# A change to a kernel

A Trainium2 kernel in Tile. Each change is traced through the code before it is run; then its result is given, and at the end why.

## The inputs

From the reference program:

~~~python
D_MODEL = 1024
BATCH = 1
SEQ = 512
DEPTH = 1
N_META = 16
EPS = 1e-6
DA_HEADS = 4
DA_HEAD_DIM = 64
DA_V_DIM = 2 * DA_HEAD_DIM
DA_WIDTH = DA_HEADS * DA_V_DIM
ROPE_THETA = 500000.0
ROPE_DIM = DA_HEAD_DIM // 4
Q_BLOCK = 128
GLA_HEADS = 4
GLA_DK = 64
GLA_DV = 128
GLA_WIDTH = GLA_HEADS * GLA_DV
GLA_GATE_RANK = 16
GLA_TAU = 16.0
GLA_CHUNK = 64
MIX_WIDTH = DA_WIDTH + GLA_WIDTH
IN_SIZES = (DA_HEADS * 2 * DA_HEAD_DIM, DA_HEADS * 2 * DA_HEAD_DIM, DA_WIDTH, GLA_HEADS * GLA_DK, GLA_HEADS * GLA_DK, GLA_WIDTH, GLA_WIDTH, GLA_GATE_RANK, GLA_GATE_RANK)
IN_WIDTH = sum(IN_SIZES)
PEER_HEADS = 8
PEER_NKEYS = 128
PEER_EXPERTS = PEER_NKEYS * PEER_NKEYS
PEER_KEY_DIM = 128
PEER_TOPK = 16
PEER_BLOCK = 256
POOL_WINDOWS = (2, 4, 8, 16)
N_POOL_GROUPS = 4
D_POOL = D_MODEL // 2
POOL_GROUP = D_POOL // N_POOL_GROUPS
N_HEADS = 8
D_LAT = D_MODEL // 8
N_IDX_HEADS = 8
D_IDX = 32
INDEX_SCALE = (N_IDX_HEADS ** -0.5) * (D_IDX ** -0.5)
ATTN_SCALE = D_LAT ** -0.5
def setup_inputs(seed=0):
    out = dict(first_inputs(seed))
    for name, value in second_inputs(seed + 1).items():
        if name != "x":
            out[name + "_2"] = value
    return out
def setup_inputs(seed=0):
    import zlib
    import numpy as np
    out = dict(_drawn_inputs(seed))
    spreads = {}
    factors = {'gla_norm_w': 2.697, 'b_gate_2': 8.0, 'kv_norm_g_2': 3.579}
    for name, (base, spread) in spreads.items():
        noise = np.random.default_rng([zlib.crc32(name.encode()), seed]).standard_normal(out[name].shape)
        drawn = base * np.exp(spread * noise) if base else spread * noise
        out[name] = jnp.asarray(drawn.astype(out[name].dtype))
    for name, factor in factors.items():
        out[name] = (out[name] * factor).astype(out[name].dtype)
    return out
~~~

## The kernel

This version passes the check below. Parts that the changes do not touch are left out, as marked.

~~~python
from contextlib import ExitStack, contextmanager
import numpy as np
import concourse.bass as bass
import concourse.tile as tile
from concourse import mybir
F32 = mybir.dt.float32
F32R = mybir.dt.float32r
I32 = mybir.dt.int32
U32 = mybir.dt.uint32
BF16 = mybir.dt.bfloat16
F16 = mybir.dt.float16
AF = mybir.ActivationFunctionType
ALU = mybir.AluOpType
AX = mybir.AxisListType
P = 128
D = 1024
S = 512
M = 16
T = S + M
# ... lines 20 to 25 stand in the diff
DA_H, DA_D, DA_V = 4, 64, 128
GLA_SUB = 32
NSUB = P // GLA_SUB
TAU = 16.0
PH, PK, PTOP = 8, 128, 16
ND = 3
ASIDE = (2, 3)
TAIL = (2, 0, 1)
GT = 32
GI = 4
GN = 8
GSCALE = 4096.0
UB = 3
# ... lines 39 to 79 left out
def row_broadcast(ap, n):
    return bass.AP(tensor=ap.tensor, offset=ap.offset, ap=[[0, P], [1, n]])
class Weights:
    def __init__(self, tc, chunks, ahead=2):
        self.tc = tc
        self.nc = tc.nc
        self.chunks = chunks
        self.raw = {}
        self.parts = {}
        self.n_dma = 0
        self.n_split = 0
        self.i = 0
        self.limit = 0
# ... lines 93 to 102 stand in the diff
    def dma(self, upto):
        while self.n_dma < min(upto, self.limit):
            name, nk, ncol, srcs = self.chunks[self.n_dma]
            t = self.raw_pool.tile([P, CW], F32, name="wraw", tag="wraw")
            v = t[:, 0:nk * ncol].rearrange("p (k c) -> p k c", k=nk)
            for k0, n, c0, nc_, src in srcs:
                self.nc.sync.dma_start(out=v[:, k0:k0 + n, c0:c0 + nc_], in_=src)
            self.raw[self.n_dma] = t
            self.n_dma += 1
    def split(self, upto):
        while self.n_split < min(upto, self.limit):
            i = self.n_split
            self.dma(i + 1)
            name, nk, ncol, srcs = self.chunks[i]
            n = nk * ncol
            raw = self.raw.pop(i)
            hi = self.hi_pool.tile([P, CW], F32R, name="whi", tag="whi")
            lo = self.lo_pool.tile([P, CW], F32R, name="wlo", tag="wlo")
            self.nc.scalar.copy(hi[:, 0:n], raw[:, 0:n])
            self.nc.vector.tensor_tensor(out=lo[:, 0:n], in0=raw[:, 0:n], in1=hi[:, 0:n].bitcast(F32), op=ALU.subtract)
            self.parts[i] = tuple(x[:, 0:n].rearrange("p (k c) -> p k c", k=nk) for x in (hi, lo))
            self.n_split += 1
    def next(self, name):
# ... lines 126 to 128 left out
        self.split(i + 1)
        self.dma(i + self.ahead + 1)
        self.split(i + 2)
# ... lines 132 to 134 left out
def cols(w, c0, n, k0=0, nk=None):
    nk = nk or w.shape[0] // P
    return w[k0 * P:(k0 + nk) * P, c0:c0 + n].rearrange("(k p) c -> p k c", p=P)
class Kernel:
    def __init__(self, ctx, tc, a, chunks):
        self.ctx, self.tc, self.nc, self.a = ctx, tc, tc.nc, a
        nc = self.nc
        self.const = ctx.enter_context(tc.tile_pool(name="const", bufs=1, reuse_waits="tile"))
        self.small = ctx.enter_context(tc.tile_pool(name="small", bufs=4, reuse_waits="tile"))
        self.xT = ctx.enter_context(tc.tile_pool(name="xT", bufs=1, reuse_waits="tile"))
        self.hold = ctx.enter_context(tc.tile_pool(name="hold", bufs=1, reuse_waits="tile"))
        self.ws = Weights(tc, chunks)
    def load_const(self, name, shape):
        t = self.const.tile(shape, F32, name=name)
# ... lines 149 to 151 left out
        return self.pool(name, bufs, space=bass.MemoryType.PSUM, **kw)
    @contextmanager
    def banks(self, p, a, b):
        with ExitStack() as st:
            self.ps_p = st.enter_context(self.psum("ps_p", p)) if p else None
            self.ps_a = st.enter_context(self.psum("ps_a", a)) if a else None
            self.ps_b = st.enter_context(self.psum("ps_b", b)) if b else None
            yield
    def pbank(self):
        return self.ps_p.tile([P, 512], F32, name="pp", tag="pp") if self.ps_p else self.bank()
# ... lines 162 to 165 left out
    def mm3(self, out, wh, wl, xh, xl, start, stop):
        mm = self.nc.tensor.matmul
        mm(out, lhsT=wh, rhs=xh, start=start, stop=False)
        mm(out, lhsT=wh, rhs=xl, start=False, stop=False)
        mm(out, lhsT=wl, rhs=xh, start=False, stop=stop)
    def split(self, hi, lo, src):
        self.nc.scalar.copy(hi, src)
        self.nc.vector.tensor_tensor(out=lo, in0=src, in1=hi.bitcast(F32), op=ALU.subtract)
    def rs_tile(self, name, n, dt=F32):
        return self.small.tile([P, 5], dt, name=name)[:, 0:n]
    def rstd(self, ss, n, width):
        ms = self.rs_tile("rs_ms", n)
        self.nc.vector.tensor_scalar(out=ms, in0=ss, scalar1=1.0 / width, scalar2=EPS, op0=ALU.mult, op1=ALU.add)
        return self.rsqrt(ms, n)
    def rsqrt(self, ms, n):
# ... lines 181 to 183 left out
        nc.vector.tensor_scalar(out=y.bitcast(I32), in0=bits, scalar1=-1.0, scalar2=float(0x5F3759DF), op0=ALU.mult, op1=ALU.add)
        nc.vector.tensor_scalar(out=nh, in0=ms, scalar1=-0.5, scalar2=None, op0=ALU.mult)
        for _ in range(3):
# ... lines 187 to 191 left out
            nc.vector.scalar_tensor_tensor(out=y, in0=t, scalar=1.5, in1=y, op0=ALU.add, op1=ALU.mult)
        return y
    @contextmanager
    def scratch(self):
        with self.tc.tile_pool(name="scr", bufs=2, reuse_waits="tile") as self.scr:
            yield
    def row_gain(self, name, tag="gain"):
        t = self.scr.tile([P, D], F32, name=tag, tag=tag, bufs=1)
        ap = self.a[name]
        self.nc.sync.dma_start(out=t, in_=row_broadcast(ap, D))
        return t
    def xt_tiles(self):
        hi = self.xT.tile([P, KD, T], F32R, name="xt_hi", tag="xt_hi")
        lo = self.xT.tile([P, KD, T], F32R, name="xt_lo", tag="xt_lo")
        return hi, lo
    def transpose_split(self, src, rows, hi, lo, col):
        nc = self.nc
        for g, part in enumerate(src):
            ps = self.bank()
            for j in range(4):
                nc.tensor.transpose(ps[:, j * P:j * P + rows], part[:rows, j * P:(j + 1) * P], self.ident[:rows, :rows])
            pv = ps.rearrange("p (j c) -> p j c", j=4)[:, :, 0:rows]
            self.split(hi[:, 4 * g:4 * g + 4, col:col + rows], lo[:, 4 * g:4 * g + 4, col:col + rows], pv)
    def normed(self, out, ap, rows, gain, aside=False):
        nc = self.nc
        if aside:
            nc.gpsimd.tensor_tensor(out=out, in0=ap, in1=gain[:rows], op=ALU.mult)
        ss = self.small.tile([P, 1], F32, name="ss")
        if rows < P:
            nc.vector.memset(ss, 1.0)
        junk = self.scr.tile([P, D], BF16, name="junk", tag="junk", bufs=1)
        nc.scalar.activation(junk[:rows], ap, AF.Square, accum_out=ss[:rows])
        r = self.rstd(ss, 1, D)
        if aside:
            nc.scalar.activation(out, out, AF.Copy, scale=r[:rows])
        else:
            nc.vector.scalar_tensor_tensor(out=out, in0=ap, scalar=r[:rows], in1=gain[:rows], op0=ALU.mult, op1=ALU.mult)
    def norm_T(self, ap, rows, gain, hi, lo, col, keep=None, aside=False):
        xs = self.scr.tile([P, D], F32, name="xs", tag="xs", bufs=2) if keep is None else keep
        self.normed(xs[:rows], ap, rows, gain, aside)
        self.transpose_split([xs[:, 0:512], xs[:, 512:D]], rows, hi, lo, col)
    def square_sum(self, ap, out):
        junk = self.scr.tile([P, D], BF16, name="junk", tag="junk", bufs=1)
        self.nc.scalar.activation(junk, ap, AF.Square, accum_out=out)
    def norm_twice(self, b, g1, g2, eng):
        nc = self.nc
        h = self.hb(b)
        hg = self.scr.tile([P, D], F32, name="hg", bufs=2)
# ... lines 240 to 244 left out
        nc.vector.tensor_scalar(out=ms[:, 0:1], in0=ss[:, 0:1], scalar1=1.0 / D, scalar2=EPS, op0=ALU.mult, op1=ALU.add)
        nc.vector.reciprocal(out=inv, in_=ms[:, 0:1])
        nc.vector.tensor_scalar(out=ms[:, 1:2], in0=ss[:, 1:2], scalar1=inv, scalar2=1.0 / D, op0=ALU.mult, op1=ALU.mult)
        nc.vector.tensor_scalar(out=ms[:, 1:2], in0=ms[:, 1:2], scalar1=EPS, scalar2=None, op0=ALU.add)
# ... lines 249 to 251 left out
        xs = self.scr.tile([P, D], F32, name="xs", tag="xs", bufs=2)
# ... lines 253 to 255 left out
    def norm_meta(self, name, gain, hi, lo, tag, bufs):
        t = self.scr.tile([P, D], F32, name=tag, tag=tag, bufs=bufs)[:M]
        self.nc.sync.dma_start(out=t, in_=self.a[name])
        self.norm_T(t, M, gain, hi, lo, 0)
    def proj_T(self, wh, wl, m, hi, lo, put, rows=P, full=True):
        c0 = m * P
        for t0, t1 in full if isinstance(full, tuple) else HALVES if full else ((M, T),):
            ps = self.pbank()[:rows, 0:t1 - t0]
            for k in range(KD):
                self.mm3(ps, wh[:, k, c0:c0 + rows], wl[:, k, c0:c0 + rows], hi[:, k, t0:t1], lo[:, k, t0:t1], k == 0, k == KD - 1)
            put(ps, t0, t1)
    def proj_copy(self, w, m, hi, lo, out, scale=None, rows=P, full=True):
        o = M if out.shape[-1] == S else 0
        def put(ps, t0, t1):
            if scale is None:
                self.nc.scalar.copy(out[:rows, t0 - o:t1 - o], ps)
            else:
                self.nc.scalar.activation(out[:rows, t0 - o:t1 - o], ps, AF.Copy, scale=scale)
        self.proj_T(w[0], w[1], m, hi, lo, put, rows, full)
    def token_blocks(self):
# ... lines 276 to 281 stand in the diff
        for wh, wl in parts:
            for k in range(wh.shape[1]):
                self.mm3(ps, hi[:, i, t0:t0 + rows], lo[:, i, t0:t0 + rows], wh[:, k, 0:n], wl[:, k, 0:n], i == 0, i == total - 1)
                i += 1
        return ps
    def load(self, b):
        self.nc.sync.dma_start(out=self.h[:, b, :], in_=self.a["x"][0, b * P:(b + 1) * P, :])
    def hb(self, b, half=None):
        return self.h[:, b, :] if half is None else self.h[:, b, half * 512:(half + 1) * 512]
    def mix1(self, st):
        nc, a, ws = self.nc, self.a, self.ws
        with self.banks(2, 2, 2), ExitStack() as left:
# ... lines 294 to 300 stand in the diff
                    for b in range(NB):
                        if b + 1 < NB:
                            self.load(b + 1)
                        self.norm_T(self.hb(b), P, gain, hi, lo, M + b * P, aside=b in ASIDE)
                        if b == 0:
                            self.norm_meta("meta_tokens", gain, hi, lo, "meta", 1)
# ... lines 307 to 333 stand in the diff
                    for i, c in enumerate((0.8, 0.5)):
                        nc.vector.tensor_scalar(out=gains[:, i, :], in0=gains[:, i, :], scalar1=c, scalar2=None, op0=ALU.mult)
                    pads = [p1.tile([P, 4, 32], F32, name=f"pad{i}") for i in range(2)]
                    for t in pads:
                        nc.gpsimd.memset(t, 0.0)
                    for b in range(NB):
                        self.head_norms(p3, mixg[:, b, :], gains[:, 1, :])
                    rows = []
                    for b in range(NB):
# ... lines 343 to 355 stand in the diff
                w1 = [ws.next("w_out"), ws.next("w_out")]
                with self.scratch():
                    gain = self.row_gain("ln2_w")
                    for b in range(NB):
                        self.add_rows(w1, mh, ml, b, 1)
                        if b == NB - 1:
                            right.close()
                            self.pe_base = self.base_stack.enter_context(self.pool("pe_base", side="right"))
                            self.hn = self.pe_base.tile([P, D], F32, name="hn")
                        self.norm_T(self.hb(b), P, gain, *self.xt, M + b * P, self.hn if b == NB - 1 else None)
    def add_rows(self, parts, hi, lo, b, half):
        hv = self.hb(b, half)
        self.nc.vector.tensor_tensor(out=hv, in0=self.proj_rows(parts, hi, lo, b + 1), in1=hv, op=ALU.add)
# ... lines 369 to 391 stand in the diff
                nc.sync.dma_start(out=w[d * 16:(d + 1) * 16, :], in_=a["gla_gate_w2_" + nm][0])
                bias = q1.tile([P, 2], F32, name="w2b" + nm)
                nc.sync.dma_start(out=bias, in_=a["gla_gate_b_" + nm][0].rearrange("(c p) -> p c", p=P))
                for pr in range(2):
                    ps = self.bank2()
                    for h in range(2):
                        nc.tensor.matmul(ps[:, h, 0:HALF], lhsT=w[:, pr * P:(pr + 1) * P], rhs=zT[:, h * HALF:(h + 1) * HALF], start=True, stop=True)
                    nc.scalar.activation(z[:, 2 * d + pr].rearrange("p (a b) -> p a b", a=2), ps[:, :, 0:HALF], AF.Identity, bias=bias[:, pr:pr + 1])
            nc.scalar.activation(e, z, AF.Abs)
            nc.scalar.activation(e, e, AF.Exp, scale=-1.0)
            nc.scalar.activation(e, e, AF.Ln, bias=1.0)
            for d in range(2):
                for pr in range(2):
                    i = 2 * d + pr
                    nc.vector.scalar_tensor_tensor(out=z[:, i], in0=z[:, i], scalar=0.0, in1=e[:, i], op0=ALU.min, op1=ALU.subtract)
                    c = self.cum[d][pr]
# ... lines 408 to 414 stand in the diff
            self.proj_copy(w, pr, hi, lo, self.gqT[:, pr], scale=0.125)
        w = ws.next("gk")
        for pr in range(2):
            self.proj_copy(w, pr, hi, lo, self.gkT[:, pr])
        self.gv = p1.tile([P, 5, 512], F32, name="gv")
        for c in range(2):
            w = ws.next("gv")
            for b, (_, n) in enumerate(self.token_blocks()):
                nc.scalar.copy(self.gv[:n, b, 256 * c:256 * c + 256], self.proj_rows([w], hi, lo, b, 256))
    def da_qk(self, q1, q2, hi, lo):
        nc, a, ws = self.nc, self.a, self.ws
        rope_c = q1.tile([P, T], F32, name="rope_c")
        rope_s = q1.tile([P, T], F32, name="rope_s")
# ... lines 428 to 450 stand in the diff
        for c in range(2):
            w = ws.next("dv")
            cs = slice(256 * c, 256 * c + 256)
            for b in range(NB):
                nc.scalar.copy(self.dv[:, b, cs], self.proj_rows([w], hi, lo, b + 1, 256))
            m = q2.tile([M, 256], F32, name="dvmeta", bufs=1)
            nc.scalar.copy(m, self.proj_rows([w], hi, lo, 0, 256))
# ... lines 458 to 473 stand in the diff
            nc.sync.dma_start(out=v[:, i, :], in_=row_broadcast(a["da_lambda_" + nm], DA_D))
        pr = pool.tile([P, 2, DA_D], F32, name="lamp")
        for i in range(2):
            nc.vector.tensor_tensor(out=pr[:, i, :], in0=v[:, 2 * i, :], in1=v[:, 2 * i + 1, :], op=ALU.mult)
# ... lines 478 to 490 stand in the diff
            den = self.small.tile([P, 2], F32, name="da_den")
# ... lines 492 to 500 stand in the diff
                nc.vector.tensor_reduce(out=nm[:, c:c + 1], in_=sv, axis=AX.XY, op=ALU.max)
                nc.vector.tensor_scalar(out=nm[:, c:c + 1], in0=nm[:, c:c + 1], scalar1=-0.125, scalar2=None, op0=ALU.mult)
                pt = p2.tile([P, T], F32, name=f"prob{c}")
                nc.scalar.activation(pt.rearrange("p (a b) -> p a b", a=2), sv, AF.Exp, bias=nm[:, c:c + 1], scale=0.125,
                                     accum_out=den[:, c:c + 1])
                pr.append(pt)
            r = self.small.tile([P, 2], F32, name="da_r")
            nc.vector.reciprocal(out=r, in_=den)
            nc.vector.tensor_tensor(out=r[:, 1:2], in0=r[:, 1:2], in1=self.nlam, op=ALU.mult)
            nc.gpsimd.tensor_tensor(out=pr[1], in0=pr[1], in1=r[:, 1:2].to_broadcast([P, T]), op=ALU.mult)
            nc.vector.scalar_tensor_tensor(out=pr[0], in0=pr[0], scalar=r[:, 0:1], in1=pr[1], op0=ALU.mult, op1=ALU.add)
            nc.gpsimd.tensor_copy(out=pad[:, h, 0:M], in_=pr[0][:, 0:M])
            ps = self.bank()
# ... lines 514 to 520 stand in the diff
        po = self.bank()
        nc.tensor.matmul(po, lhsT=aTm, rhs=self.dvm, start=True, stop=False)
        for h in range(DA_H):
            hs = slice(h * P, (h + 1) * P)
            for j in range(4):
                nc.tensor.matmul(po[:, hs], lhsT=aT[:, h, j, :], rhs=dv[:, j, hs], start=False, stop=h == 3 and j == 3)
        nc.scalar.copy(mix, po)
    def gla_pair(self, p, w, pr, mix):
        nc = self.nc
        SC = 1.0 / TAU
        G, NS = GLA_SUB, S // GLA_SUB
        gq, gk, gv = self.gqT[:, pr, :], self.gkT[:, pr, :], self.gv
        cum = [self.cum[d][pr] for d in range(2)]
        mids = p.tile([P, 2, NS], F32, name="mids")
        ref = p.tile([P, 2, NB], F32, name="bref")
        qd, qo, kd = [], [], []
        for d in range(2):
            c = cum[d]
# ... lines 539 to 541 left out
            for dst, n, r, nm in ((qd, G, mids, "qd"), (qo, P, ref, "qo")):
                e = w.tile([P, S], F32, name="qe", bufs=1)
                nc.vector.tensor_tensor(out=e.rearrange("p (n g) -> p n g", g=n), in0=c[:, M:T].rearrange("p (n g) -> p n g", g=n),
                                        in1=r[:, d, :, None].to_broadcast([P, S // n, n]), op=ALU.subtract)
                nc.scalar.activation(e, e, AF.Exp, scale=SC)
                q = p.tile([P, S], F32, name=f"{nm}{d}")
                nc.gpsimd.tensor_tensor(out=q, in0=e, in1=gq[:, M:T], op=ALU.mult)
                dst.append(q)
# ... lines 550 to 554 left out
        for b in range(NB):
            s0 = M + b * P
            ko = [None, None]
            for d in range(2):
                c = cum[d]
# ... lines 560 to 573 left out
            for kb in range(5):
                rows = M if kb == 0 else P
                t = w.tile([P, 2, P], F32, name=f"at{kb}", bufs=1)
                if kb - 1 == b:
# ... lines 578 to 588 left out
                    nc.gpsimd.tensor_tensor(out=t, in0=t, in1=t2, op=ALU.add)
                else:
# ... lines 591 to 593 left out
                    for h in range(2):
                        o = 64 * h
                        nc.tensor.matmul(ps[:rows, h, 0:P], lhsT=ko[d][o:o + 64, c0:c0 + rows],
                                         rhs=qo[d][o:o + 64, b * P:(b + 1) * P], start=True, stop=True)
                    nc.scalar.copy(t[:rows], ps[:rows, :, 0:P])
                at.append(t)
            po = self.bank()
            for h in range(2):
                hd = 2 * pr + h
                for kb in range(5):
                    rows = M if kb == 0 else P
                    nc.tensor.matmul(po[:, h * P:(h + 1) * P], lhsT=at[kb][:rows, h, :], rhs=gv[:rows, kb, hd * P:(hd + 1) * P],
                                     start=kb == 0, stop=kb == 4)
            nc.scalar.copy(mix[:, b, 256 * pr:256 * (pr + 1)], po[:, 0:256])
    def pool(self, name, bufs=1, **kw):
        return self.tc.tile_pool(name=name, bufs=bufs, reuse_waits="tile", **kw)
    def peer(self, outer):
        nc, tc, a = self.nc, self.tc, self.a
        hi, lo = self.xt
        GB = NB - 1
        base = self.pe_base
        with ExitStack() as st:
# ... lines 616 to 618 left out
            dram = st.enter_context(tc.tile_pool(name="pe_dram", bufs=1, space=bass.MemoryType.DRAM))
# ... lines 620 to 623 left out
            left, right = [st.enter_context(ExitStack()) for _ in range(2)]
            kept = {}
            with self.pool("pe_u", 2, side="right") as up:
# ... lines 627 to 644 left out
    def route_all(self, hi, lo, idx, gate, gates, GB, fill):
        nc, tc, a = self.nc, self.tc, self.a
        with self.pool("rt1") as p1:
# ... lines 648 to 651 left out
            with self.ws.opened("wq", 2), self.pool("rt0", 2) as q2:
                sk = q2.tile([P, 16, P], F32, name="sk", bufs=1)
                for g in range(4):
                    raw = q2.tile([P, 4, P], F32, name="skraw")
# ... lines 656 to 660 left out
                for c in range(8):
                    wh, wl = self.ws.next("wq")
                    qT = q2.tile([P, 2, S], F32, name="pqT")
# ... lines 664 to 724 left out
    def spread_gates(self, fill, g2, iota, ijg, gates, t0):
        nc = self.nc
        ps = self.bank()
        for r in range(3):
            nc.tensor.transpose(ps[:, r * P:(r + 1) * P], ijg[:, r, :], self.ident)
        it, jt, gh, gl = [g2.tile([P, P], F16, name=n) for n in ("it", "jt", "gh", "gl")]
# ... lines 731 to 735 left out
        for t in range(P // GT):
            stage = g2.tile([P, PK, GT], F32, name="stage", bufs=1)
            for m0 in range(0, GT, GN):
# ... lines 739 to 747 left out
                for m in range(0, GN, 4):
                    pg = self.bank()
# ... lines 750 to 825 left out
    def experts(self, n, parts, blocks=range(ND)):
        c, v = parts
        for b in blocks:
            for j in range(2):
                bs, cs = slice(b * P, (b + 1) * P), slice(j * 512, (j + 1) * 512)
                self.mm3(self.accs[b][j], c[0][:, bs], c[1][:, bs], v[0][:, cs], v[1][:, cs], n == 0, n == PK - 1)
    def dense_values(self, outer, cp, vp, left, right, kept, acts, gates, gather, GB):
        nc = self.nc
        with ExitStack() as st:
            ps_acc = st.enter_context(self.psum("ps_acc", 1))
            self.accs = [[ps_acc.tile([P, 512], F32, name=f"acc{b}{j}") for j in range(2)] for b in range(ND)]
            for n, i in enumerate(range(SPILL, PK)):
# ... lines 838 to 840 left out
            cp = right.enter_context(self.pool("pe_c1", 2, side="right"))
            self.index_tiles(outer)
            self.scratch_left = outer.enter_context(ExitStack())
            self.scratch_left.enter_context(self.scratch())
            lp = st.enter_context(self.pool("pe_last", VT))
            ap = st.enter_context(self.pool("pe_acts", 2))
            gains = [self.row_gain(n, f"gain{i}") for i, n in enumerate(("final_norm_w", "norm1_g_2"))]
            self.xt = self.xt_tiles()
            self.norm_meta("meta_2", gains[1], *self.xt, "xs", 2)
            def done(b, eng=nc.gpsimd):
                xs = self.norm_twice(b, *gains, eng)
                return lambda: self.transpose_split([xs[:, 0:512], xs[:, 512:D]], P, *self.xt, M + b * P)
            last = []
            for i in range(SPILL):
                at = ap.tile([P, ND * P], F32, name="at")
# ... lines 856 to 868 left out
            right.close()
            self.base_stack.close()
            outer.enter_context(self.ws.opened("down"))
            self.ws.dma(self.ws.i + 2)
            self.pending = []
            for b in TAIL:
# ... lines 875 to 878 left out
                for j in range(2):
                    hv = self.hb(b, j)
                    nc.vector.tensor_tensor(out=hv, in0=self.accs[b][j], in1=hv, op=ALU.add)
# ... lines 882 to 891 left out
    def index_tiles(self, st):
        p0 = st.enter_context(self.pool("l2"))
# ... lines 894 to 896 left out
        self.bias = [p0.tile([P, M + (b + 1) * P], F32, name=f"bias{b}") for b in range(NB)]
        self.fill = p0.tile([P, P], F32, name="fill")
        self.m8 = p0.tile([P, 8], F32, name="m8")
        self.index = st.enter_context(ExitStack())
        q1 = self.q1 = self.index.enter_context(self.pool("sai"))
        self.kiT = q1.tile([P, T], F32, name="kiT")
        self.qiT = q1.tile([P, 2, S], F32, name="qiT")
        self.craw = q1.tile([P, T], F32, name="craw")
# ... lines 905 to 907 left out
    def _layer2(self, out):
        nc, a, ws = self.nc, self.a, self.ws
        hi, lo = self.xt
        cn, cnT, bias, bg = self.cn, self.cnT, self.bias, self.bg
        with ExitStack() as right:
            self.select_keys(hi, lo)
            with self.pool("l2m") as p0:
                mT = p0.tile([P, KD, S], F32, name="mT")
                ws.beside = self.top_keys()
                for r, mixer in ((0, self.pool_mixer), (2, self.short_conv)):
                    with self.pool("bx") as p1:
                        x = p1.tile([P, 4, S], F32, name="br_x")
                        with ExitStack() as st:
                            mixer(st, hi, lo, x)
                        with self.pool("bs") as p2, self.pool("brw", 2) as p3:
                            th, tl = self.split_branch(p2, x, 4)
                            for j2 in range(4):
                                gs = self.branch_gates(p3, r, j2, hi, lo, bg)
                                self.branch_sum(r, j2, 4, th, tl, gs, mT, r == 0)
                for _ in ws.beside:
                    pass
                with self.pool("bg") as p1, self.pool("bx") as p2:
                    qT = p2.tile([P, 8, S], F32, name="qT2")
                    for c in range(4):
                        w = ws.next("q2")
                        for m in range(2):
                            self.proj_copy(w, m, hi, lo, qT[:, 2 * c + m, :], full=False)
                    with self.pool("sa2", 2) as p3:
                        self.sparse_attention(p3, qT, cn, cnT, bias)
                        nc.vector.tensor_scalar(out=bg[:, 8:16], in0=bg[:, 8:16], scalar1=0.5, scalar2=None, op0=ALU.mult)
                        gs = [self.branch_gates(p1, 1, j2, hi, lo, bg, str(j2), True) for j2 in range(4)]
                    with self.pool("bs") as p3:
                        th, tl = self.split_branch(p3, qT, 8)
                        for j2 in range(4):
# ... lines 942 to 951 stand in the diff
            self.xt = self.xt_tiles()
            w1 = [ws.next("w_o"), ws.next("w_o")]
            ffw = right.enter_context(self.pool("ffw", 2))
            with self.scratch():
                gain = self.row_gain("norm2_g_2")
                for b in range(NB):
                    self.add_rows(w1, mh, ml, b, 1)
                    if b < NB - 1:
                        self.norm_T(self.hb(b), P, gain, *self.xt, M + b * P)
                xs = self.scr.tile([P, D], F32, name="xs", tag="xs", bufs=2)
                self.normed(xs, self.hb(b), P, gain)
                first = self.gate_up(ffw, *self.xt, (M, M + 2 * P))
                self.transpose_split([xs[:, 0:512], xs[:, 512:D]], P, *self.xt, M + b * P)
            mo.close()
            self.swiglu(out, ffw, first)
    def gate_up(self, pool, hi, lo, piece, parts=None):
        nc, ws = self.nc, self.ws
        if parts is None:
            parts = ws.next("gate"), ws.next("up"), [pool.tile([P, S], F32, name=f"ffg{m}") for m in range(2)]
        wg, wu, sg = parts
        for m in range(2):
            self.proj_T(*wg, m, hi, lo, lambda ps, t0, t1: nc.scalar.activation(sg[m][:, t0 - M:t1 - M], ps, AF.Silu), full=(piece,))
        for m in range(2):
            self.proj_T(*wu, m, hi, lo, lambda ps, t0, t1: nc.vector.tensor_tensor(
                out=sg[m][:, t0 - M:t1 - M], in0=ps, in1=sg[m][:, t0 - M:t1 - M], op=ALU.mult), full=(piece,))
        return parts
    def split_branch(self, pool, x, n):
        th = pool.tile([P, n, S], F32R, name="br_hi")
        tl = pool.tile([P, n, S], F32R, name="br_lo")
        for j in range(n):
            self.split(th[:, j, :], tl[:, j, :], x[:, j, :])
        return th, tl
    def branch_gates(self, pool, r, j2, hi, lo, bg, tag="", by_tanh=False):
        wg = self.ws.next("gate%d" % r)
        gs = []
        for m in range(2):
            j = 2 * j2 + m
            g = pool.tile([P, S], F32, name="sg%d" % m + tag)
            bias = bg[:, r * 8 + j:r * 8 + j + 1]
            self.proj_T(wg[0], wg[1], m, hi, lo, lambda ps, t0, t1: self.nc.scalar.activation(
                g, ps, *((AF.Tanh, bias, 0.5) if by_tanh else (AF.Sigmoid, bias))), full=False)
            if by_tanh:
                self.nc.vector.tensor_scalar(out=g, in0=g, scalar1=0.5, scalar2=0.5, op0=ALU.mult, op1=ALU.add)
            gs.append(g)
        return gs
    def branch_sum(self, r, j2, n, th, tl, gs, mT, first):
        nc = self.nc
        wy = self.ws.next("wy%d" % r)
        for m in range(2):
# ... lines 1001 to 1004 left out
            if first:
                nc.vector.tensor_tensor(out=mT[:, j, :], in0=ps, in1=g, op=ALU.mult)
            else:
                nc.vector.tensor_tensor(out=g, in0=ps, in1=g, op=ALU.mult)
                nc.gpsimd.tensor_tensor(out=mT[:, j, :], in0=mT[:, j, :], in1=g, op=ALU.add)
    def latent(self, p2, cn, cnT):
        nc, craw = self.nc, self.craw
        kg = p2.tile([P, P], F32, name="kvg", bufs=1)
# ... lines 1013 to 1015 left out
        rows = self.token_blocks()
        raws = []
        for b, (t0, n) in enumerate(rows):
            ps = self.bank()
            nc.tensor.transpose(ps[:n, 0:P], craw[:, t0:t0 + n], self.ident)
            t = p2.tile([P, P], F32, name=f"crow{b}", bufs=1)
            nc.scalar.copy(t[:n], ps[:n, 0:P])
            junk = p2.tile([P, P], F32, name="cjunk")
# ... lines 1024 to 1026 left out
        for b, (t0, n) in enumerate(rows):
# ... lines 1028 to 1030 left out
            nc.scalar.copy(cnT[:, t0:t0 + n], ps[:, 0:n])
    def pool_mixer(self, st, hi, lo, out):
        nc, ws, a = self.nc, self.ws, self.a
        p1 = st.enter_context(self.tc.tile_pool(name="pool_mixer1", bufs=1, reuse_waits="tile"))
        p2 = st.enter_context(self.tc.tile_pool(name="pool_mixer2", bufs=2, reuse_waits="tile"))
        pw = p1.tile([P, 4, P], F32, name="pw")
        nc.sync.dma_start(out=pw, in_=a["pool_w_2"][0].rearrange("g c d -> c g d"))
        psc = p1.tile([P, 4], F32, name="pscale")
        nc.sync.dma_start(out=psc, in_=a["pool_scale_2"][0].rearrange("(g p) -> p g", p=P))
        for g2 in range(2):
            w = ws.next("pool")
            for m in range(2):
                g = 2 * g2 + m
                win = WINDOWS[g]
                u = p2.tile([P, T], F32, name="pu", bufs=1)
# ... lines 1046 to 1048 left out
                while step < win:
                    nxt = p2.tile([P, T], F32, name=f"pwin{i % 2}", bufs=1)
                    lo_t += step
                    nc.vector.tensor_tensor(out=nxt[:, lo_t:T], in0=cur[:, lo_t:T], in1=cur[:, lo_t - step:T - step], op=ALU.add)
# ... lines 1053 to 1055 left out
                d = p2.tile([P, S], F32, name="pd", bufs=1)
                nc.vector.scalar_tensor_tensor(out=d, in0=cur[:, M:T], scalar=1.0 / win, in1=u[:, M:T], op0=ALU.mult, op1=ALU.subtract)
# ... lines 1058 to 1060 left out
    def short_conv(self, st, hi, lo, out):
        nc, ws, a = self.nc, self.ws, self.a
        p1 = st.enter_context(self.tc.tile_pool(name="short_conv1", bufs=1, reuse_waits="tile"))
        p2 = st.enter_context(self.tc.tile_pool(name="short_conv2", bufs=2, reuse_waits="tile"))
# ... lines 1065 to 1096 left out
        ps = self.bank2()
# ... lines 1098 to 1100 left out
    def select_keys(self, hi, lo):
        nc, ws, bias, fill, kiT, qiT = self.nc, self.ws, self.bias, self.fill, self.kiT, self.qiT
        wq, wk = self.w_index
        def first(piece):
# ... lines 1105 to 1114 left out
        q1 = self.q1
# ... lines 1116 to 1160 left out
    def sparse_attention(self, p2, qT, cn, cnT, bias):
        nc = self.nc
        for b in range(NB):
# ... lines 1164 to 1166 left out
            for hg in range(2):
# ... lines 1168 to 1187 left out
                for j in range(b + 2):
                    rows = M if j == 0 else P
# ... lines 1190 to 1193 left out
        nc, ws = self.nc, self.ws
        hi, lo = self.xt
# ... lines 1196 to 1249 left out
        for half in range(2):
# ... lines 1251 to 1281 left out
        for half in range(2):
# ... lines 1283 to 1320 left out
~~~

## The check

Each version is built for the chip and then run in the instruction-level simulator with its race detector on. The run must end, and the outputs must be finite and agree with the reference within bounds. A version can fail by a data race, a semaphore race, a deadlock, NaN or inf, wrong values, a read of memory that it has not written, or a refusal by the build. The simulator fills memory that was never written with NaN and refuses most reads of bytes that still belong to an earlier tile. Tile gives a tile its slot at its first write; tiles of one tag take their slots in the order in which the code first writes them, while other ready work may be reordered; a deadlock over slots is found when the kernel is built.

## Change 1, to the kernel above

~~~diff
--- before.py
+++ after.py
@@ -20,6 +20,7 @@
 NB = S // P
 KD = D // P
 HALF = T // 2
+SIDES = (slice(0, P // 2), slice(P // 2, P))
 HALVES = ((0, M + 2 * P), (M + 2 * P, T))
 EPS = 1e-6
 CW = 2048
@@ -93,10 +94,10 @@
         self.beside = iter(())
         self.ahead = ahead
     @contextmanager
-    def opened(self, upto, bufs=3):
+    def opened(self, upto, bufs=3, raw=2):
         with ExitStack() as st:
             mk = lambda name, bufs: st.enter_context(self.tc.tile_pool(name=name, bufs=bufs, side="right", reuse_waits="tile"))
-            self.raw_pool, self.hi_pool, self.lo_pool = mk("w_raw", 2), mk("w_hi", bufs), mk("w_lo", bufs)
+            self.raw_pool, self.hi_pool, self.lo_pool = mk("w_raw", raw), mk("w_hi", bufs), mk("w_lo", bufs)
             self.limit = max(i for i, c in enumerate(self.chunks) if c[0] == upto) + 1
             yield
             assert self.i == self.limit, (self.i, self.limit)
@@ -276,6 +277,7 @@
         return [(0, M)] + [(M + P * b, P) for b in range(NB)]
     def proj_rows(self, parts, hi, lo, blk, n=512):
         t0, rows = self.token_blocks()[blk]
+        t0 -= T - hi.shape[-1]
         ps = self.pbank()[:rows, 0:n]
         total = sum(wh.shape[1] for wh, _ in parts)
         i = 0
@@ -294,7 +296,7 @@
             with ws.opened("dv", 2):
                 hi, lo = self.xt_tiles()
                 with self.scratch():
-                    self.h = self.hold.tile([P, NB, D], F32, name="h")
+                    self.h = self.hold.tile([P, NB, D], F32, name="x", tag="h")
                     self.load(0)
                     gain = self.row_gain("ln1_w")
                     self.ident = self.load_const("c_ident", [P, P])
@@ -307,27 +309,34 @@
                     self.upper, self.lower = [self.load_const(n, [P, P]) for n in ("c_upper", "c_lower")]
                 pg, pq = [left.enter_context(self.pool(n)) for n in ("mg", "qk")]
                 mixg = pg.tile([P, NB, 512], F32, name="mixg")
-                gr = pg.tile([P, NB, 512], F32, name="gr")
                 self.qT = pq.tile([P, 4, S], F32, name="qT")
-                self.kT = pq.tile([P, 4, T], F32, name="kT")
+                gate_inputs = pq.tile([P, 2, 4, T], F32, name="gi", tag="ks")
+                self.kl = pq.tile([P, 4, T], F32R, name="kl")
                 self.dv = pq.tile([P, NB, 512], F32, name="dv")
                 self.dvm = pq.tile([P, 512], F32, name="dvm")
                 with self.pool("g1") as p1:
-                    self.gla_inputs(p1, hi, lo)
+                    self.gla_inputs(p1, hi, lo, gate_inputs, self.hold.tile([P, 6, T], F32, name="gl", tag="h"))
+                    self.ks = pq.tile([P, 4, 2, T], F32R, name="ks", tag="ks")
                     with self.pool("gla") as p, self.pool("glaw", 2) as w, \
                             self.pool("di1", side="right") as r1, self.pool("di2", 2, side="right") as r2:
                         for pr in range(2):
                             self.gla_pair(p, w, pr, mixg)
+                        self.h = self.hold.tile([P, NB, D], F32, name="h", tag="h")
+                        for b in range(NB):
+                            self.load(b)
                         self.da_qk(r1, r2, hi, lo)
                         self.da_v(r2, hi, lo)
             self.base_stack = st.enter_context(ExitStack())
             with ExitStack() as right:
-                right.enter_context(ws.opened("w_out", 2))
+                right.enter_context(ws.opened("w_out", 2, 1))
                 pm = right.enter_context(self.pool("mo", side="right"))
-                mh = pm.tile([P, KD, T], F32R, name="mh")
-                ml = pm.tile([P, KD, T], F32R, name="ml")
-                with self.pool("d1") as p1, self.pool("dat", 2) as p2, self.pool("o2", 2) as p3:
-                    self.nlam = self.da_lambda(p1)
+                mh = pm.tile([P, KD, S], F32R, name="mh")
+                ml = pm.tile([P, KD, S], F32R, name="ml")
+                with self.pool("d1") as p1, ExitStack() as inner:
+                    self.nlam = p1.tile([P, 1], F32, name="lamn")
+                    with self.pool("lam") as p2:
+                        self.da_lambda(p2, self.nlam)
+                    p2, p3 = [inner.enter_context(self.pool(n, 2)) for n in ("dat", "o2")]
                     gains = p1.tile([P, 2, P], F32, name="mgain")
                     nc.sync.dma_start(out=gains[:, 0, :], in_=row_broadcast(a["da_subln_w"], P))
                     nc.sync.dma_start(out=gains[:, 1, :], in_=row_broadcast(a["gla_norm_w"], P))
@@ -343,13 +352,12 @@
                         mixd = p2.tile([P, 512], F32, name="mixd")
                         self.diff_attention(p2, b, pads[b % 2], mixd)
                         if b == 0:
-                            self.out_gate(gr, hi, lo)
+                            self.out_gate(p3, mixg, hi, lo)
                             w0 = [ws.next("w_out"), ws.next("w_out")]
                         self.head_norms(p3, mixd, gains[:, 0, :])
-                        nc.gpsimd.tensor_tensor(out=mixg[:, b, :], in0=mixg[:, b, :], in1=gr[:, b, :], op=ALU.mult)
                         rows.append([mixd, mixg[:, b, :]])
                         for i in ([b - 1] if b else []) + ([b] if b == NB - 1 else []):
-                            self.transpose_split(rows[i], P, mh, ml, M + i * P)
+                            self.transpose_split(rows[i], P, mh, ml, i * P)
                             self.add_rows(w0, mh, ml, i, 0)
                 left.close()
                 self.xt = self.xt_tiles()
@@ -369,23 +377,22 @@
     def head_norms(self, pool, x, gain):
         nc = self.nc
         ss = self.small.tile([P, 4], F32, name="mss")
-        sq = pool.tile([P, 4, P], F32, name="msq")
+        sq = pool.tile([P, 4, P], F32, name="msq", bufs=1)
         nc.scalar.activation(sq, x.rearrange("p (h v) -> p h v", h=4), AF.Square)
         nc.vector.tensor_reduce(out=ss, in_=sq, axis=AX.X, op=ALU.add)
         r = self.rstd(ss, 4, P)
         for h in range(4):
             xh = x[:, h * P:(h + 1) * P]
             nc.vector.scalar_tensor_tensor(out=xh, in0=xh, scalar=r[:, h:h + 1], in1=gain, op0=ALU.mult, op1=ALU.mult)
-    def gla_inputs(self, p1, hi, lo):
+    def gla_inputs(self, p1, hi, lo, inputs, sums):
         nc, a, ws = self.nc, self.a, self.ws
-        self.cum = [[p1.tile([P, T], F32, name=f"cum{d}{pr}") for pr in range(2)] for d in range(2)]
+        self.cum = [[sums[:, 2 * d + pr] for pr in range(2)] for d in range(2)]
         with self.pool("gi1") as q1:
             zT = q1.tile([32, T], F32, name="zT")
             self.proj_copy(ws.next("z"), 0, hi, lo, zT, rows=32)
             ones = q1.tile([P, T], F32, name="ones")
             nc.gpsimd.memset(ones, 1.0)
-            z = q1.tile([P, 4, T], F32, name="gz")
-            e = q1.tile([P, 4, T], F32, name="ge")
+            z, e = inputs[:, 0], inputs[:, 1]
             for d, nm in enumerate(("f", "b")):
                 w = q1.tile([32, 256], F32, name="w2" + nm)
                 nc.gpsimd.memset(w, 0.0)
@@ -408,7 +415,7 @@
                     nc.vector.tensor_tensor_scan(out=c, data0=ones, data1=z[:, i], initial=0.0, op0=ALU.mult, op1=ALU.add)
                     if d == 1:
                         nc.vector.tensor_tensor(out=c, in0=z[:, i], in1=c, op=ALU.subtract)
-        self.gqT = p1.tile([P, 2, T], F32, name="gqT")
+        self.gqT = sums[:, 4:6]
         self.gkT = p1.tile([P, 2, T], F32, name="gkT")
         w = ws.next("gq")
         for pr in range(2):
@@ -428,23 +435,35 @@
         rot = q1.tile([P, P], F32, name="rot")
         for t, nm in ((rope_c, "c_rope_c"), (rope_s, "c_rope_s"), (rot, "c_rot")):
             nc.sync.dma_start(out=t, in_=a[nm])
-        def rope(out):
-            def put(ps, t0, t1):
-                raw = q2.tile([P, 512], F32, name="rraw")[:, 0:t1 - t0]
+        def rope(put):
+            def take(ps, t0, t1):
+                raw = q2.tile([P, HALVES[0][1]], F32, name="rraw")[:, 0:t1 - t0]
                 nc.scalar.copy(raw, ps)
                 ps2 = self.pbank()[:, 0:t1 - t0]
                 nc.tensor.matmul(ps2, lhsT=rot, rhs=raw, start=True, stop=True)
-                t = q2.tile([P, 512], F32, name="rtmp")[:, 0:t1 - t0]
+                t = q2.tile([P, HALVES[0][1]], F32, name="rtmp")[:, 0:t1 - t0]
                 nc.vector.tensor_tensor(out=t, in0=ps2, in1=rope_s[:, t0:t1], op=ALU.mult)
                 nc.gpsimd.tensor_tensor(out=raw, in0=raw, in1=rope_c[:, t0:t1], op=ALU.mult)
-                o = T - out.shape[1]
-                nc.vector.tensor_tensor(out=out[:, t0 - o:t1 - o], in0=raw, in1=t, op=ALU.add)
+                put(raw, t, t0, t1)
+            return take
+        def put_q(h):
+            def put(raw, t, t0, t1):
+                nc.vector.tensor_tensor(out=self.qT[:, h, t0 - M:t1 - M], in0=raw, in1=t, op=ALU.add)
             return put
-        for nm, dst, full in (("dq", self.qT, False), ("dk", self.kT, True)):
+        def put_k(h):
+            def put(raw, t, t0, t1):
+                nc.vector.tensor_tensor(out=raw, in0=raw, in1=t, op=ALU.add)
+                for c, (own, other) in enumerate((SIDES, SIDES[::-1])):
+                    high = self.ks[own, h, c, t0:t1]
+                    nc.scalar.copy(high, raw[own])
+                    nc.scalar.copy(self.ks[other, h, c, t0:t1], raw[own])
+                    nc.vector.tensor_tensor(out=self.kl[own, h, t0:t1], in0=raw[own], in1=high.bitcast(F32), op=ALU.subtract)
+            return put
+        for nm, put, first in (("dq", put_q, M), ("dk", put_k, 0)):
             for half in range(2):
                 wh, wl = ws.next(nm)
                 for m in range(2):
-                    self.proj_T(wh, wl, m, hi, lo, rope(dst[:, 2 * half + m, :]), full=full)
+                    self.proj_T(wh, wl, m, hi, lo, rope(put(2 * half + m)), full=((first, HALVES[0][1]), HALVES[1]))
     def da_v(self, q2, hi, lo):
         nc, ws = self.nc, self.ws
         nc.gpsimd.memset(self.dvm, 0.0)
@@ -458,16 +477,18 @@
             for j in range(2):
                 h = 2 * c + j
                 nc.sync.dma_start(out=self.dvm[32 * h:32 * h + M, h * P:(h + 1) * P], in_=m[:, j * P:(j + 1) * P])
-    def out_gate(self, gr, hi, lo):
+    def out_gate(self, pool, mix, hi, lo):
         nc, ws = self.nc, self.ws
         for c in range(2):
             w = ws.next("gr")
             for b in range(NB):
-                g = gr[:, b, 256 * c:256 * c + 256]
+                g = pool.tile([P, 256], F32, name="gr")
                 ps = self.proj_rows([w], hi, lo, b + 1, 256)
                 nc.scalar.activation(g, ps, AF.Tanh, scale=0.5)
                 nc.vector.scalar_tensor_tensor(out=g, in0=g, scalar=1.0, in1=ps, op0=ALU.add, op1=ALU.mult)
-    def da_lambda(self, pool):
+                x = mix[:, b, 256 * c:256 * c + 256]
+                nc.gpsimd.tensor_tensor(out=x, in0=x, in1=g, op=ALU.mult)
+    def da_lambda(self, pool, neg):
         nc, a = self.nc, self.a
         v = pool.tile([P, 4, DA_D], F32, name="lamv")
         for i, nm in enumerate(("q1", "k1", "q2", "k2")):
@@ -478,13 +499,16 @@
         s = pool.tile([P, 2], F32, name="lams")
         nc.vector.tensor_reduce(out=s, in_=pr, axis=AX.X, op=ALU.add)
         nc.scalar.activation(s, s, AF.Exp)
-        neg = pool.tile([P, 1], F32, name="lamn")
         nc.vector.tensor_tensor(out=neg, in0=s[:, 1:2], in1=s[:, 0:1], op=ALU.subtract)
         nc.vector.tensor_scalar(out=neg, in0=neg, scalar1=-(0.8 - 0.6), scalar2=None, op0=ALU.add)
-        return neg
     def diff_attention(self, p2, b, pad, mix):
         nc = self.nc
-        qT, kT, dv = self.qT, self.kT, self.dv
+        ks, kl, dv = self.ks, self.kl, self.dv
+        qs = p2.tile([P, 4, 2, P], F32R, name="qs", bufs=1)
+        for c, (own, other) in enumerate((SIDES, SIDES[::-1])):
+            x, high = self.qT[own, :, b * P:(b + 1) * P], qs[own, :, c, :]
+            nc.scalar.copy(high, x)
+            nc.vector.tensor_tensor(out=qs[other, :, c, :], in0=x, in1=high.bitcast(F32), op=ALU.subtract)
         aT = p2.tile([P, 4, 4, P], F32, name="aT", bufs=1)
         for h in range(DA_H):
             nm = self.small.tile([P, 2], F32, name="da_nm")
@@ -492,9 +516,9 @@
             ps = [self.bank2() for c in range(2)]
             for j in range(2):
                 for c in range(2):
-                    o = 64 * c
-                    nc.tensor.matmul(ps[c][:, j, 0:HALF], lhsT=qT[o:o + 64, h, b * P:(b + 1) * P],
-                                     rhs=kT[o:o + 64, h, j * HALF:(j + 1) * HALF], start=True, stop=True)
+                    kj = slice(j * HALF, (j + 1) * HALF)
+                    nc.tensor.matmul(ps[c][:, j, 0:HALF], lhsT=qs[:, h, c, :], rhs=ks[:, h, c, kj], start=True, stop=False)
+                    nc.tensor.matmul(ps[c][:, j, 0:HALF], lhsT=qs[SIDES[c], h, c, :], rhs=kl[SIDES[c], h, kj], start=False, stop=True)
             pr = []
             for c in range(2):
                 sv = ps[c][:, :, 0:HALF]
@@ -514,7 +538,7 @@
             for j in range(4):
                 nc.tensor.transpose(ps[:, j * P:(j + 1) * P], pr[0][:, M + j * P:M + (j + 1) * P], self.ident)
             nc.scalar.copy(aT[:, h, :, :], ps.rearrange("p (j c) -> p j c", j=4))
-        aTm = p2.tile([P, P], F32, name="aTm")
+        aTm = p2.tile([P, P], F32, name="aTm", bufs=1)
         ps = self.bank()
         nc.tensor.transpose(ps[:, 0:P], pad.rearrange("p h k -> p (h k)"), self.ident)
         nc.scalar.copy(aTm, ps[:, 0:P])
@@ -942,10 +966,10 @@
                             self.branch_sum(1, j2, 8, th, tl, gs[j2], mT, False)
                 mo = right.enter_context(ExitStack())
                 pm = mo.enter_context(self.pool("mo", side="right"))
-                mh = pm.tile([P, KD, T], F32R, name="mh")
-                ml = pm.tile([P, KD, T], F32R, name="ml")
+                mh = pm.tile([P, KD, S], F32R, name="mh")
+                ml = pm.tile([P, KD, S], F32R, name="ml")
                 for j in range(KD):
-                    self.split(mh[:, j, M:T], ml[:, j, M:T], mT[:, j, :])
+                    self.split(mh[:, j, :], ml[:, j, :], mT[:, j, :])
             w0 = [ws.next("w_o"), ws.next("w_o")]
             for b in range(NB):
                 self.add_rows(w0, mh, ml, b, 0)
~~~

### Trace

1. The hunks, in order.
   - `SIDES`: two 64-partition slices.
   - `opened`: gains `raw`; `w_raw` may have one slot.
   - `proj_rows`: `t0` is shifted by `T - hi.shape[-1]`.
   - `self.h`: first tile is now "x", tag "h", in `hold`.
   - Tiles: `gr` and `kT` go; `gate_inputs` and `ks` share tag "ks"; `kl` is added; "gl" and a second "h" join tag "h"; x is loaded again.
   - `mh`, `ml`: S wide in both layers. `w_out` opens with `raw=1`. `da_lambda` gets its own pool.
   - `out_gate`: multiplies into `mixg` itself. `msq` and `aTm` drop to one slot.
   - `gla_inputs`: `cum`, `gqT`, `z`, `e` become slices.
   - `da_qk`: q and k come in two pieces; k is split into F32R parts.
   - `diff_attention`: split q, two matmuls per score piece.

2. Does tag "h" ever lose live data? The writing order is x, gl, h. x is last read by `self.norm_T(self.hb(b), ...)` in the first loop, before `gla_inputs` writes `cum`. gl holds four `cum` rows and `gqT` at 4:6, and `gla_pair` reads them for pr 0 and 1. The second `h` is made after that loop, and `self.load(b)` for b = 0..3 fills all of [P, 4, 1024] from `x`. Nothing had been added to h before, so the reload equals the old contents. `da_qk` and `da_v` read neither `cum` nor `gqT`. The loads wait for gl's release, which depends only on earlier work. Closed.

3. Tag "ks": `gate_inputs` is 2·4·528·4 = 16896 bytes and `ks` is 4·2·528·4, the same. `z` and `e` end with the scans in `gla_inputs`; `ks` is first written in `put_k`. `inputs[:, 0]` has shape [P, 4, T], as the old `gz` had. `sums[:, 4:6]` has [P, 2, T], and `proj_copy` sees last dimension T, so o = 0. Closed.

4. Does a single `w_raw` slot hang? Take the chunks gr, gr and four of w_out as g..g+5. `next` at g splits g, issues DMAs for g+1 and g+2, then splits g+1. The DMA of g+2 needs the slot of g+1, which is freed by a split written later in the code. That split needs only DMA g+1 and the second hi/lo slot, never DMA g+2. The blocked DMA can be passed by ready work, so no cycle arises.

5. The tightest trip is the second `ws.next("w_out")`, chunk g+3. It asks for DMA g+5 and then for split g+4. The hi slots hold g+2 and g+3 (`w0`) until `add_rows(w0, ...)` for block 3. Thus DMA g+5 waits on raw g+4, which waits on split g+4, which waits on `w0`'s matmuls. Those need `mh`, `ml` and h, and none needs g+5. `row_gain("ln2_w")` comes later on sync but is independent of it. The hi wait already existed with two slots. The chain has an end.

6. Row indices with S-wide `mh`: `T - S` = 16. Block b+1 gives t0 = 16 + 128b − 16 = 128b: 0, 128, 384 for b = 0, 1, 3, ending at 512. `transpose_split` writes columns `i * P` to match. With the T-wide `xt` the shift is zero, so `gv`, `dv` and the gate keep their positions, meta block 0 included. The second layer fills `mh[:, j, :]` for all KD rows before `add_rows`. Callers in left-out lines cannot be checked; a T-wide operand is unaffected.

7. q and k pieces: dq uses (16, 272) and (272, 528), written at 0:256 and 256:512 of `qT`. dk uses (0, 272) and (272, 528). `rraw` and `rtmp` are 272 wide, enough for both. The projections still take one `pbank` and the rotation another, with two slots, as before.

8. Is every byte of `ks`, `kl` and `qs` written? For c = 0, own is 0:64 and other is 64:128; `ks[own, h, 0]` and `ks[other, h, 0]` both get rounded `raw[0:64]`. For c = 1 the halves swap. `kl` gets its lower half at c = 0 and its upper half at c = 1. In `qs`, own rows hold high q and other rows hold low q. All h run through 0..3. So every operand byte is written.

9. What is the sum? The first matmul contracts 128 rows: q_hi·k_hi from own rows plus q_lo·k_hi from the others. The second contracts `SIDES[c]`: q_hi·k_lo. Only lo·lo is dropped, as in `mm3`. The old code's offset `64 * c` matches `SIDES[c]`. Precision is of the kind used for the projections.

10. Are the new operands legal? `raw[own]` and `high` start in the same quadrant, as do `x` and its `high`, so the Vector hang that the Trainium skill gives for inputs in different quadrants is not met. Only outputs cross, from 0 to 64 or back, through dim 0. Scalar writes F32R by `copy`, and Vector writes F32R differences, the forms the existing split uses. GpSimd's multiply in `out_gate` touches only `mixg` and `g`, both in SBUF.

11. PSUM: each `ps[c][:, j, 0:HALF]` gets `start=True, stop=False`, then `start=False, stop=True` at the same address, with no other group between on that c and j. If j selects a bank, no start clears another group; if both lay in one bank, each group still closes before the next opens there. The two matmuls have 128 and 64 rows. The Trainium skill warns of different row tiles of one mode in one bank; here the second shares rows with the full-height first. Matmuls end in program order by that skill's TensorE page.

12. `out_gate` runs at b == 0, after `head_norms` has scaled all four `mixg` blocks. Both halves of all blocks are multiplied before `transpose_split(rows[0], ...)`, which comes at b = 1. Each `gr` slot is a [P, 256] tile written before its read. `neg` in `da_lambda` is written by the subtraction before the in-place add, and the lam pool closes with only `nlam` kept in `d1`.

13. Space in the attention phase, bytes per partition. xT 33792, hold 16384, weights 8192 + 16384 + 16384, `mh`/`ml` 32768, mg and qk 51968, d1 2080, dat 8448 + 4096 + 8192 + 512 + 4096 = 25344, o2 4096. Sum: 207392 of about 212992, leaving 5600 for const and small. Visible constants are 3 × 512 and small tiles some 10 × 4 × 32, about 2.8 KiB. The phase grows by about 1.5 KiB over before. Constants in left-out lines could narrow this, so the sum stays the least certain item. The gla phase shrinks: qk and mg +8704, g1 −12672, di2 −3840.

14. No fault has been found. The riskiest new access is `ks` read across all 128 partitions, closed by `nc.scalar.copy(self.ks[other, h, c, t0:t1], raw[own])`. The single raw slot ends its chain in `add_rows(w0, ...)`. What remains is the space left for constants. The forecast is a pass.

Verdict before the run: it passes the check (chance of passing: 83 in 100).

### Result

The version passed the check.

## Why change 1 passed

A near version deadlocked:

~~~text
DeadlockException: Deadlock detected!
Tile whi_520 (needed by I-522, InstTensorCopy from kernel.py::122) is waiting for a slot of tag 'whi' (without tag= or offset=, a tile's tag is its name) of pool 'w_hi' (bufs=2); all of that tag's slots are held by whi_309, whi_410.
Tile wraw_629 (needed by I-630, InstDMACopy from kernel.py::110) is waiting for a slot of tag 'wraw' (without tag= or offset=, a tile's tag is its name) of pool 'w_raw' (bufs=2); all of that tag's slots are held by wraw_408, wraw_518.
Tile gl_294 (needed by I-439, InstActivation from kernel.py::274) is waiting for a slot of tag 'h' of pool 'hold' (bufs=1); all of that tag's slots are held by x_90.
[cut]
~~~

From that version to this one:

~~~diff
--- before.py
+++ after.py
@@ -322,4 +322,7 @@
                         for pr in range(2):
                             self.gla_pair(p, w, pr, mixg)
+                        self.h = self.hold.tile([P, NB, D], F32, name="h", tag="h")
+                        for b in range(NB):
+                            self.load(b)
                         self.da_qk(r1, r2, hi, lo)
                         self.da_v(r2, hi, lo)
~~~

The easiest place to break was tag 'h' of pool 'hold' (bufs=1 in the message). `gl`, holding `cum` and `gqT`, can take that slot only once the input tile is released, which depends on all accesses of that tile.

The passing version writes `self.h = self.hold.tile([P, NB, D], F32, name="h", tag="h")` after the `gla_pair` loop and refills it with `self.load(b)` for four blocks. Later users of `self.hb` then touch the new tile. The last printed read of the old one is `self.norm_T(self.hb(b), ...)` in the first loop, so the order x, gl, h can complete. No `add_rows` has run yet, so reloading `x` restores the same values.

The near version lacks only these lines. There `self.h` is still the tile x, and `add_rows` reads and writes it long after `gl` is due. x waits for those uses, and they wait on results computed from `gl`. The message names this: gl_294 waits for tag 'h', "held by x_90". The `whi` and `wraw` waits listed first are likely downstream, since the differing lines touch neither pool and the message is cut. The rule, that a slot frees only after every access of its tile, comes from the language's release rule and this message.

On a chip. No chip run of this version is shown, and a pass in the simulator leaves that open.

The trace in hindsight. The forecast was right. Step 2 decided it: it put the last read of x before `gla_inputs` and placed the new `h` and its reload after `gla_pair`. It asked about lost data rather than the slot cycle, but its ordering facts close both.

Step 3 is false in "`z` and `e` end with the scans": for d == 1 `in0=z[:, i]` is read after the scan. That read is still inside `gla_inputs`, so the conclusion stands.

Step 13's sum recounts to 207392, leaving about 5,400 of about 212,800; its allowance for const and small rested partly on left-out lines. The result settles that space doubt, step 6's unseen callers of `proj_rows`, and step 4's single-slot chain. Step 14 ranked `ks` as riskiest, whereas the near run shows the tag 'h' handover breaking.

To carry over. When a new tile shares a one-slot tag with an older tile, check that every later use of the old name has been moved to a fresh, refilled tile; otherwise, where such a use waits on results from the new tile, the old tile cannot be released and the build finds a deadlock.
